# A change to a kernel

A Trainium2 kernel in raw Bass. Each change is traced through the code before it is run; then its result is given, and at the end why.

## The inputs

From the reference program:

~~~python
D_MODEL = 1024
BATCH = 1
SEQ = 256
DEPTH = 1
HEAD_DIM = 64
N_HEADS = D_MODEL // HEAD_DIM
N_HEADS_MOBA = N_HEADS // 2
N_HEADS_DIL = N_HEADS - N_HEADS_MOBA
MOBA_BLOCK = 256
MOBA_TOPK = 3
Q_BLOCK = 128
DILATED_BRANCHES = ((128, 1), (512, 4), (2048, 16))
D_FF = ((8 * D_MODEL // 3 + 255) // 256) * 256
ROPE_THETA = 10000.0
RMS_EPS = 1e-6
NEG_INF = -1e30
ATTN_SCALE = 1.0 / math.sqrt(HEAD_DIM)
kernel_name = "hybrid_moba_dilated_parallel_heads"
_drawn_inputs = setup_inputs
def setup_inputs(seed: int = 0) -> dict:
    key = jax.random.key(seed)
    ks = jax.random.split(key, 12)
    f32 = jnp.float32
    x = jax.random.normal(ks[0], (BATCH, SEQ, D_MODEL), f32)
    attn_norm = 1.0 + 0.02 * jax.random.normal(ks[1], (D_MODEL,), f32)
    w_in = jax.random.normal(ks[2], (D_MODEL, 3 * D_MODEL), f32) * D_MODEL ** -0.5
    moba_out_norm = 1.0 + 0.02 * jax.random.normal(ks[3], (N_HEADS_MOBA * HEAD_DIM,), f32)
    dil_out_norm = 1.0 + 0.02 * jax.random.normal(ks[4], (N_HEADS_DIL * HEAD_DIM,), f32)
    w_out = jax.random.normal(ks[5], (D_MODEL, D_MODEL), f32) * D_MODEL ** -0.5
    ffn_norm = 1.0 + 0.02 * jax.random.normal(ks[6], (D_MODEL,), f32)
    w_gate = jax.random.normal(ks[7], (D_MODEL, D_FF), f32) * D_MODEL ** -0.5
    w_up = jax.random.normal(ks[8], (D_MODEL, D_FF), f32) * D_MODEL ** -0.5
    w_down = jax.random.normal(ks[9], (D_FF, D_MODEL), f32) * D_FF ** -0.5
    final_norm = 1.0 + 0.02 * jax.random.normal(ks[10], (D_MODEL,), f32)
    return {"x": x, "attn_norm": attn_norm, "w_in": w_in,
            "moba_out_norm": moba_out_norm, "dil_out_norm": dil_out_norm,
            "w_out": w_out, "ffn_norm": ffn_norm, "w_gate": w_gate,
            "w_up": w_up, "w_down": w_down, "final_norm": final_norm}
def setup_inputs(seed=0):
    import zlib
    import numpy as np
    out = dict(_drawn_inputs(seed))
    spreads = {}
    factors = {'moba_out_norm': 5.565, 'dil_out_norm': 5.325, 'ffn_norm': 4.907, 'final_norm': 2.935}
    for name, (base, spread) in spreads.items():
        noise = np.random.default_rng([zlib.crc32(name.encode()), seed]).standard_normal(out[name].shape)
        drawn = base * np.exp(spread * noise) if base else spread * noise
        out[name] = __import__('jax').numpy.asarray(drawn.astype(out[name].dtype))
    for name, factor in factors.items():
        out[name] = (out[name] * factor).astype(out[name].dtype)
    return out
~~~

## The kernel

This version passes the check below. Parts that the changes do not touch are left out, as marked.

~~~python
import concourse.bass as bass
from concourse import mybir
from contextlib import ExitStack
SEQ, D_MODEL, HEAD_DIM, D_FF = 256, 1024, 64, 2816
EPS = 1e-6
MEAN_SCALE = D_MODEL ** -0.5
P = 128
SH = SEQ // P
KT = D_MODEL // P
NB = 512
GW = D_MODEL // 2
GH = GW // HEAD_DIM
# ... lines 13 to 15 left out
RING = 12
QUAD = 4
NQ = RING // QUAD
FC = 256
NCH = D_FF // FC
FT = FC // P
QKV_BLOCKS = 6 * KT
OUT_BLOCKS = KT * D_MODEL // NB
GU_BLOCKS = KT
DOWN_BLOCKS = FT * D_MODEL // NB
STEP_BLOCKS = GU_BLOCKS + DOWN_BLOCKS
# ... lines 27 to 30 left out
PAIRS = BLOCKS // 2
HR = (STEP1 + STEP_BLOCKS) // RING
HI0, LO0 = (STEP1 + RING - LAG_HI) // 2, (STEP1 + RING - LAG_LO) // 2
EARLY_HI = (RING + QUAD) // 2
# ... lines 35 to 84 stand in the diff
        return 0, [2 * i + r for i in range(4)], P
    return 1, [4 * (u - 1) + 2 * i + r for i in range(2)], SEQ
def build(nc, x, x_turned, weights, gains, final_norm, table, out):
    f32, f32r, bf16 = mybir.dt.float32, mybir.dt.float32r, mybir.dt.bfloat16
    ALU, ACT = mybir.AluOpType, mybir.ActivationFunctionType
    ctx = ExitStack()
    with ctx:
        def sb(name, shape, dt=f32):
# ... lines 93 to 112 stand in the diff
        qkT_hi = sb("qkT_hi", [P, 2, HPAIRS, SEQ], f32r)
# ... lines 114 to 146 stand in the diff
        first_sem = {b: raw_full[b // QUAD] if (b + n) % QUAD == 0 else sem(f"raw_first{b}")
                     for b, n in FIRST_LOADS.items()}
        in_gain = sem("in_gain")
        warm_ready = sem("warm_ready")
# ... lines 151 to 159 left out
        xt_hi = sem("xt_hi")
        xt_lo = sem("xt_lo")
        v_taken = sem("v_taken")
        rotary_ready = sem("rotary_ready")
# ... lines 164 to 170 stand in the diff
        qk_hi = sem("qk_hi")
        scored = sem("scored")
        max_ready = sem("max_ready")
        exp_done = sem("exp_done")
        valued = sem("valued")
        rsum_ready = sem("rsum_ready")
        o_ready = sem("o_ready")
        ot_hi = sem("ot_hi")
        ot_lo = sem("ot_lo")
# ... lines 180 to 188 left out
        in_h = sem("in_h")
# ... lines 190 to 200 left out
        def _(sp):
            def load_xT(j):
                sp.dma_start(xT[:, 2 * j:2 * j + 2, :], x_turned[:, 2 * j:2 * j + 2, :]).then_inc(in_xT[j], 16)
            def quad(q, pos):
                sp.dma_start(raw[:, pos * QUAD:(pos + 1) * QUAD, :].rearrange("p b n -> p (b n)"),
                             weights[bass.ds(q, 1), :, :].rearrange("q p n -> (q p) n")).then_inc(raw_full[pos], 16)
            load_xT(0)
            for b, full in FIRST_LOADS.items():
                n = b % QUAD
                sp.dma_start(raw[:, b:b + full, :].rearrange("p b n -> p (b n)"),
                             weights[b // QUAD, :, n * NB:(n + full) * NB]).then_inc(first_sem[b], 16)
                if b in (1, 2, 4):
                    load_xT((1, 2, 4).index(b) + 1)
            sp.wait_ge(lo_ready, 2)
            quad(NQ, 0)
            for s in range(SH):
                sp.dma_start(xs[:, s, :], x[0, s * P:(s + 1) * P, :]).then_inc(in_x[s], 16)
            sp.dma_start(tab[:, 0:C_MASK], table[:, 0:C_MASK]).then_inc(in_tab, 16)
            for pos in range(1, NQ):
                sp.wait_ge(lo_ready, 2 * pos + 2)
                quad(NQ + pos, pos)
            sp.dma_start(tab[:, C_MASK:C_END], table[:, C_MASK:C_END]).then_inc(in_mask, 16)
            def ring_quad(r, pos):
                sp.wait_ge(lo_ready, r * (RING // 2) + (2 * pos + 2 - RING // 2))
                quad(r * NQ + pos, pos)
# ... lines 226 to 239 stand in the diff
            ring_quad(HR, 2)
            with sp.Fori(1, BLOCKS // RING - HR) as c:
                ring_quad(c + HR, 0)
                place_squares(c)
                ring_quad(c + HR, 1)
                ring_quad(c + HR, 2)
            for q in range(BLOCKS // RING * NQ, BLOCKS // QUAD):
                sp.wait_ge(lo_ready, 2 * q - 4)
                quad(q, q % NQ)
            place_squares(NCH - 2)
            for s in range(SH):
                for n in range(2):
                    sp.wait_ge(*((fin_dve, 1) if (s, n) == (1, 0) else (fin_ready, s + n + 1)))
                    sp.dma_start(out[0, s * P:(s + 1) * P, n * NB:(n + 1) * NB],
                                 normed[:, s, n, :]).then_inc(out_sent, 16)
            sp.wait_ge(out_sent, 16 * 2 * SH)
        @block.tensor
        def _(pe):
# ... lines 258 to 262 left out
            def x_turn(j):
                dst = bank[4 + j]
                for a in range(2):
                    for s in range(SH):
                        kt = 2 * j + a
                        ins = pe.transpose(dst[:, a * SEQ + s * P:a * SEQ + (s + 1) * P],
                                           xs[:, s, kt * P:(kt + 1) * P], ident)
                ins.then_inc(xt_pe, 1)
            def item(it):
                kind = it[0]
                if kind == "turn":
                    _, g, qk_i, s = it
                    n = g * 4 + qk_i * 2 + s
                    if n == 0:
                        pe.wait_ge(in_tab, 16)
                    pe.wait_ge(rotated, n + 1)
# ... lines 279 to 291 stand in the diff
                    half, _, keys = attention_tile(2 * u)
                    for i in range(NB // keys):
                        for r in range(2):
                            head = attention_tile(2 * u + r)[1][i]
                            rows = slice(64 * r, 64 * r + 64)
                            dst = bank[4 + r][:, i * keys:(i + 1) * keys]
                            q_at = (rows, 0, head // 2, slice(half * P, (half + 1) * P))
                            k_at = (rows, 1, head // 2, slice(0, keys))
                            if u == 0:
                                ins = pe.matmul(dst, qkT_first[rows, 0, head // 2, :],
                                                qkT_first[rows, 1, head // 2, :], start=True, stop=True)
                                continue
                            pe.matmul(dst, qkT_hi[q_at], qkT_hi[k_at], start=True, stop=False)
# ... lines 305 to 326 stand in the diff
                    kb = keys // P
                    for i, head in enumerate(heads):
# ... lines 329 to 342 stand in the diff
                elif kind == "ffnturn":
# ... lines 344 to 350 stand in the diff
                if i < SINGLES:
                    pe.wait_ge(*((lo_ready, i // 2 + 1) if i % 2 else (lo_single, i // 2 + 1)))
                elif k % 2 == 0:
                    pe.wait_ge(lo_ready, i // 2 + 1)
# ... lines 355 to 362 stand in the diff
                                     k == 0, k == KT - 1)
                ins.then_inc(blk_done, 1)
            def out_block(i, s):
                t = i - QKV_BLOCKS
                g, n, kk = t // 8, t // 4 % 2, t % 4
                if s == 0 and kk % 2 == 0:
                    pe.wait_ge(lo_ready, i // 2 + 1)
                if n == 0 and kk == 0:
# ... lines 371 to 377 stand in the diff
                ins = three_pass(bank[2 * n + s][:], o_hi[:, k, cols], o_lo[:, k, cols], i % RING, kk == 0, kk == 3)
                if s == SH - 1:
                    ins.then_inc(blk_done, 1)
            pe.wait_ge(warm_ready, 1)
            for _ in range(WARM):
                pe.matmul(bank[7][:], warm[:, 0:P], warm[:], start=True, stop=True)
            for i in range(QKV_BLOCKS):
                qkv_block(i)
                for it in PLAN.get(i, []):
                    item(it)
            for i in range(QKV_BLOCKS, QKV_BLOCKS + OUT_BLOCKS // 2):
                for s in range(SH):
                    out_block(i, s)
                for it in PLAN.get(i, []):
                    item(it)
# ... lines 393 to 399 left out
            def gate_up(k, s, slot):
                cols = slice(s * P, (s + 1) * P)
                ins = three_pass(bank[4 + s][:], x_hi[:, k, cols], x_lo[:, k, cols], slot, k == 0, k == KT - 1)
                if s == SH - 1:
                    ins.then_inc(blk_done, 1)
                elif k == KT - 1:
                    ins.then_inc(gu_half, 1)
            def turn_last_hidden():
                pe.wait_ge(hid_ready, NCH * 2)
                pe.wait_ge(xt_lo, 2 * KT)
                for t in range(FT):
                    for s in range(SH):
                        ins = pe.transpose(bank[6][:, (t * SH + s) * P:(t * SH + s + 1) * P],
                                           hid[:, s, t * P:(t + 1) * P], ident)
                ins.then_inc(ht_pe, 1)
            def down(c, pair0, slot0, first, last):
                for t in range(FT):
# ... lines 417 to 419 left out
                    for n in range(2):
                        for s in range(SH):
                            ins = three_pass(bank[2 * n + s][:], h_hi[:, t * SH + s, :], h_lo[:, t * SH + s, :],
                                             slot0 + 2 * t + n, first and t == 0, False)
                        ins.then_inc(blk_done, 1)
# ... lines 425 to 437 left out
            def first_chunk(k, s):
                if s == 0:
                    if k % 2 == 0:
                        pe.wait_ge(lo_ready, FFN0 // 2 + k // 2 + 1)
                    pe.wait_ge(xt_lo, KT + k + 1)
                if k == 0 and s == 1:
                    pe.wait_ge(xt_lo, KT + 4)
                gate_up(k, s, (FFN0 + k) % RING)
            pe.wait_ge(xt_lo, KT + 2)
# ... lines 447 to 462 left out
            for s in range(SH):
                for n in range(2):
                    for t in range(FT):
                        cols = slice((t * SH + s) * P, (t * SH + s + 1) * P)
                        ins = three_pass(bank[2 * n + s][:], hidden_last[0][:, cols], hidden_last[1][:, cols],
                                         2 * t + n, False, t == FT - 1)
                    ins.then_inc(blk_done, 1)
        @block.scalar
        def _(act):
            act.dma_start(gain[:], gains[:, :]).then_inc(in_gain, 16)
            act.wait_ge(warm_ready, 1)
            act.activation(warm_out[:, 0:1], warm[:, 0:1], ACT.Exp)
            def split_hi(slot, pos, quad_round, done):
                if quad_round is not None:
                    act.wait_ge(raw_full[pos], quad_round)
                if done is not None:
                    act.wait_ge(blk_done, done)
                act.activation(w_hi[:, slot:slot + 2, :], raw[:, slot:slot + 2, :], ACT.Copy).then_inc(hi_ready, 1)
            def split_single(b):
                if b in first_sem:
                    act.wait_ge(first_sem[b], 16)
                act.activation(w_hi[:, b, :], raw[:, b, :], ACT.Copy).then_inc(hi_ready if b % 2 else hi_single, 1)
# ... lines 485 to 491 left out
            def ffn_turn(n):
                act.wait_ge(xt_pe, n + 1)
                for a in range(2):
                    k = 2 * n + a
                    act.activation(x_hi[:, k, :], bank[4 + n][:, a * SEQ:(a + 1) * SEQ], ACT.Copy,
                                   scale=gain[:, G_FFN + k:G_FFN + k + 1]).then_inc(xt_hi, 1)
# ... lines 498 to 505 left out
            for k in range(KT):
                if k % 2 == 0:
                    act.wait_ge(in_xT[k // 2], 16)
                act.activation(x_hi[:, k, :], xT[:, k, :], ACT.Copy,
                               scale=gain[:, G_ATTN + k:G_ATTN + k + 1]).then_inc(xt_hi, 1)
# ... lines 511 to 513 left out
            for s in range(SH):
                act.wait_ge(in_x[s], 16)
                sum_squares(xs[:, s, :], D_MODEL, ssq[:, s:s + 1])
            def residual_squares(n):
                for s in range(SH):
                    act.wait_ge(res_done, 4 + 2 * n + s + 1)
                    sum_squares(xs[:, s, n * NB:(n + 1) * NB], NB, (ssq2 if n else ssq)[:, 6 + s:7 + s],
                                MEAN_SCALE)
# ... lines 522 to 529 stand in the diff
                        act.activation(vals[:, g, s, :], bank[2 * (j % 2) + s][:], ACT.Copy,
                                       scale=rstd[:, s:s + 1]).then_inc(v_taken, 1)
                elif kind == "turn":
                    _, g, qk_i, s = it
                    act.wait_ge(turned, g * 4 + qk_i * 2 + s + 1)
                    if g:
                        act.wait_ge(scored, 3)
                    src = bank[TURN_BANK[qk_i][s]][:].rearrange("p (h s) -> p h s", h=HPAIRS)
                    scale = 1.0 if qk_i else HEAD_DIM ** -0.5
                    if s == 0:
                        act.activation(qkT_first[:, qk_i, :, :], src, ACT.Copy, scale=scale).then_inc(qk_first, 1)
                        act.wait_ge(qk_first, 2 * g + qk_i + 1)
                        src, scale = qkT_first[:, qk_i, :, :], 1.0
                    act.activation(qkT_hi[:, qk_i, :, s * P:(s + 1) * P], src, ACT.Copy, scale=scale).then_inc(qk_hi, 1)
                elif kind == "score":
                    _, g, u = it
                    for t in (2 * u, 2 * u + 1):
                        half, heads, keys = attention_tile(t)
                        T = g * SC_TILES + t
                        act.wait_ge(max_ready, T + 1)
                        for i, head in enumerate(heads):
                            piece = probs[:, T % 4, i * keys:(i + 1) * keys]
                            ins = act.activation(piece, piece, ACT.Exp, bias=neg_max[:, g, half, head:head + 1],
                                                 scale=-1.0, accum_out=sums[:, g, half, head:head + 1])
                        ins.then_inc(exp_done, 1)
                elif kind == "oturn":
# ... lines 556 to 564 stand in the diff
                    ffn_turn(it[1])
            for i in range(FFN0):
                for it in PLAN.get(i, []):
                    if it[0] == "oturn":
                        act.wait_ge(o_ready, it[1] * 2 + it[2] + 1)
                    item(it)
                if i % 2 and (i - 1 + RING - LAG_HI) // 2 >= EARLY_HI:
                    split_pair((i - 1 + RING - LAG_HI) // 2)
            def gated(c, done, first, halves=range(SH)):
                if first:
                    act.wait_ge(rstd_ready, rstd_count["ffn"])
                for s in halves:
                    act.wait_ge(*((blk_done, done) if s else (gu_half, c + 1)))
                    if not first:
                        act.wait_ge(hid_ready, c * 2 + (s - 1))
                    act.activation(silu[:, s, :], bank[4 + s][:, 0:FC], ACT.Silu,
                                   scale=rstd[:, 6 + s:7 + s]).then_inc(silu_done, 1)
            def hidden_hi(c):
                act.wait_ge(in_h, c * 16 * JS + 16 * JS)
                act.activation(hidden[0], placed, ACT.Copy).then_inc(ht_hi, 1)
            def last_hidden_hi():
                act.wait_ge(ht_pe, 1)
                act.activation(hidden_last[0], bank[6][:], ACT.Copy).then_inc(ht_hi, 1)
# ... lines 588 to 597 left out
            act.dma_start(gain_out[:], final_norm.partition_broadcast(P)).then_inc(in_gout, 16)
# ... lines 599 to 615 left out
            def finish(s, n):
                act.wait_ge(rstd_ready, rstd_count["final"] + s)
                act.wait_ge(gained, 2 * s + n + 1)
                act.activation(normed[:, s, n, :], normed[:, s, n, :], ACT.Copy,
                               scale=rstd[:, 8 + s:9 + s]).then_inc(fin_ready, 1)
# ... lines 621 to 629 left out
        def _(dve):
            dve.memset(warm[:], 0.0).then_inc(warm_ready, 1)
            def split_lo(slot, ready):
                dve.wait_ge(hi_ready, ready)
                dve.tensor_tensor(w_lo[:, slot:slot + 2, :], raw[:, slot:slot + 2, :],
                                  w_hi[:, slot:slot + 2, :].bitcast(f32), ALU.subtract).then_inc(lo_ready, 1)
            def split_pair(p):
                split_lo(2 * p % RING, p + 1)
            def ffn_turn(n):
                dve.wait_ge(xt_hi, KT + 2 * n + 2)
                for a in range(2):
                    k = 2 * n + a
                    dve.scalar_tensor_tensor(x_lo[:, k, :], bank[4 + n][:, a * SEQ:(a + 1) * SEQ],
                                             gain[:, G_FFN + k:G_FFN + k + 1], x_hi[:, k, :].bitcast(f32),
                                             ALU.mult, ALU.subtract).then_inc(xt_lo, 1)
            for k in range(KT):
                dve.wait_ge(xt_hi, k + 1)
                dve.scalar_tensor_tensor(x_lo[:, k, :], xT[:, k, :], gain[:, G_ATTN + k:G_ATTN + k + 1],
                                         x_hi[:, k, :].bitcast(f32), ALU.mult, ALU.subtract).then_inc(xt_lo, 1)
                dve.wait_ge(*((hi_ready, k // 2 + 1) if k % 2 else (hi_single, k // 2 + 1)))
                dve.tensor_tensor(w_lo[:, k, :], raw[:, k, :], w_hi[:, k, :].bitcast(f32),
# ... lines 651 to 657 stand in the diff
                dve.wait_ge(blk_done, j * KT + KT)
                if g == w == 0:
                    dve.wait_ge(rotary_ready, s + 1)
                if n:
                    dve.wait_ge(rotated, n)
                dve.tensor_tensor(rope_a[:].rearrange("p (h d) -> p h d", h=GH), src,
                                  cos.unsqueeze(1).to_broadcast([P, GH, HEAD_DIM]), ALU.mult).then_inc(rope_mul, 1)
                dve.tensor_tensor(rope_b[:].rearrange("p (h a d) -> p h a d", h=GH, a=2), swapped,
                                  sin.rearrange("p (a d) -> p a d", a=2).unsqueeze(1)
                                  .to_broadcast([P, GH, 2, HEAD_DIM // 2]), ALU.mult).then_inc(rope_mul, 1)
                dve.wait_ge(rope_mul, 2 * n + 2)
                if g:
                    dve.wait_ge(turned, 2 * w + s + 1)
                dve.tensor_tensor(rot[:, w, s, :], rope_a[:], rope_b[:], ALU.add).then_inc(rotated, 1)
# ... lines 672 to 685 stand in the diff
                    dve.wait_ge(qk_hi, g * 4 + qk_i * 2 + s + 1)
                    if s == 0:
                        dve.tensor_tensor(qkT_lo[at], qkT_first[:, qk_i, :, :], qkT_hi[at].bitcast(f32),
                                          ALU.subtract).then_inc(qk_lo, 1)
                    else:
                        dve.scalar_tensor_tensor(qkT_lo[at], bank[TURN_BANK[qk_i][s]][:].rearrange(
                            "p (h s) -> p h s", h=HPAIRS), 1.0 if qk_i else HEAD_DIM ** -0.5,
                            qkT_hi[at].bitcast(f32), ALU.mult, ALU.subtract).then_inc(qk_lo, 1)
                elif kind == "score":
                    _, g, u = it
                    if it == ("score", 0, 0):
                        dve.wait_ge(in_mask, 16)
                    dve.wait_ge(scored, g * 3 + u + 1)
                    for t in (2 * u, 2 * u + 1):
# ... lines 700 to 707 stand in the diff
                                out=probs[:, T % 4, i * keys:(i + 1) * keys],
                                in0=bank[4 + t % 2][:, i * keys:(i + 1) * keys], in1=tab[:, m0:m0 + keys],
# ... lines 710 to 749 stand in the diff
                    for s in range(SH):
                        dve.wait_ge(rstd_ready, rstd_count[f"o{g}{s}"])
                        if g:
                            dve.wait_ge(res_done, 2 * n + s + 1)
                        cols = xs[:, s, n * NB:(n + 1) * NB]
                        dve.scalar_tensor_tensor(cols, bank[2 * n + s][:], rstd[:, 2 + 2 * g + s:3 + 2 * g + s], cols,
                                                 ALU.mult, ALU.add).then_inc(res_done, 1)
                elif kind == "ffnturn":
                    ffn_turn(it[1])
            for i in range(FFN0):
                for it in PLAN.get(i, []):
                    item(it)
                if i % 2 and (i - 1 + RING - LAG_LO) // 2 >= SINGLES // 2:
                    split_pair((i - 1 + RING - LAG_LO) // 2)
            def multiply(c, halves=range(SH), first=False):
                for s in halves:
                    dve.wait_ge(silu_done, c * 2 + (s + 1))
                    if not first:
                        dve.wait_ge(hid_turned, c * 2 + (s - 1))
                    dve.scalar_tensor_tensor(hid[:, s, :], bank[4 + s][:, FC:2 * FC], rstd[:, 6 + s:7 + s],
                                             silu[:, s, :], ALU.mult, ALU.mult).then_inc(hid_ready, 1)
# ... lines 771 to 778 stand in the diff
                dve.wait_ge(ht_hi, c + 1)
                dve.tensor_tensor(hidden[1], placed, hidden[0].bitcast(f32), ALU.subtract).then_inc(ht_lo, 1)
            def last_hidden_lo():
                dve.wait_ge(ht_hi, NCH)
                dve.tensor_tensor(hidden_last[1], bank[6][:], hidden_last[0].bitcast(f32),
                                  ALU.subtract).then_inc(ht_lo, 1)
            split_pair(36)
            item(("ffnturn", 2))
            item(("ffnturn", 3))
            split_pair(37)
            split_pair(38)
            multiply(0, [0], first=True)
            split_pair(39)
            multiply(0, [1], first=True)
            turn_squares(0, first=True)
# ... lines 794 to 810 left out
            def with_gain(s, n):
                dve.wait_ge(res_done, 8 + 2 * s + n + 1)
                dve.tensor_tensor(normed[:, s, n, :], xs[:, s, n * NB:(n + 1) * NB],
                                  gain_out[:, n * NB:(n + 1) * NB], ALU.mult).then_inc(gained, 1)
            dve.wait_ge(in_gout, 16)
            for s in range(SH):
                for n in range(2):
                    cols = xs[:, s, n * NB:(n + 1) * NB]
                    dve.wait_ge(blk_done, BLOCKS - 4 + 2 * s + n + 1)
                    dve.tensor_tensor(cols, bank[2 * n + s][:], cols, ALU.add).then_inc(res_done, 1)
# ... lines 821 to 826 left out
            dve.tensor_scalar(normed[:, 1, 0, :], normed[:, 1, 0, :], rstd[:, 9:10], None, ALU.mult).then_inc(fin_dve, 1)
        @block.gpsimd
        def _(pool):
# ... lines 830 to 832 left out
            def link(ins):
                made[0] += 1
                ins.then_inc(msq_step, 1)
                pool.wait_ge(msq_step, made[0])
            def inverse_rms(cols, width, squares):
                pool.wait_ge(sq_done, squares)
# ... lines 839 to 841 left out
            def inverse_rms_of_parts(cols, first, second):
                c = slice(*cols)
                pool.wait_ge(sq_done, first)
# ... lines 845 to 854 left out
def kernel(**inputs):
# ... lines 856 to 860 left out
    inv_freq = np.float32(10000.0) ** (-np.arange(0, HEAD_DIM, 2, dtype=np.float32) / np.float32(HEAD_DIM))
    ang = np.arange(SEQ, dtype=np.float32)[:, None] * inv_freq[None, :].astype(np.float32)
    half = HEAD_DIM // 2
    for s in range(SH):
        a = ang[s * P:(s + 1) * P]
        c0 = C_ROPE + s * 2 * HEAD_DIM
        s0 = c0 + HEAD_DIM
        table[:, c0:c0 + half] = table[:, c0 + half:c0 + HEAD_DIM] = np.cos(a)
        table[:, s0 + half:s0 + HEAD_DIM] = np.sin(a)
        table[:, s0:s0 + half] = -np.sin(a)
    t, k = np.arange(SEQ)[:, None], np.arange(SEQ)[None, :]
    rel = t - k
    seen = [(rel >= 0).astype(int), sum(((rel >= 0) & (rel <= w) & (rel % d == 0)).astype(int)
                                        for w, d in ((128, 1), (512, 4), (2048, 16)))]
# ... lines 875 to 880 stand in the diff
    get = {n: np.ascontiguousarray(a) for n, a in inputs.items()}
# ... lines 882 to 889 stand in the diff
            loads += quads(get["w_out"][g * GW:(g + 1) * GW, n * NB:(n + 1) * NB].reshape(4, P, NB))
    def gate_up(c):
        cols = np.arange(c * FC, (c + 1) * FC)
        if c < NCH - 1:
            cols = cols.reshape(FT, SQ, JS).transpose(2, 0, 1).reshape(-1)
        return quads(np.concatenate([get["w_gate"][:, cols], get["w_up"][:, cols]], axis=1).reshape(KT, P, NB))
    def down(c):
        w = get["w_down"][c * FC:(c + 1) * FC].reshape(FT, P, 2, NB).transpose(0, 2, 1, 3)
        return quads(w.reshape(FT * 2, P, NB))
# ... lines 899 to 902 left out
    x = get["x"]
    x_turned = x[0].T.reshape(KT, P, SEQ).transpose(1, 0, 2)
# ... lines 905 to 915 left out
~~~

## The check

Each version is built for the chip and then run in the instruction-level simulator with its race detector on. The run must end, and the outputs must be finite and agree with the reference within bounds. A version can fail by a data race, a semaphore race, a deadlock, NaN or inf, wrong values, a read of memory that it has not written, or a refusal by the build. The simulator fills memory that was never written with NaN and refuses most reads of bytes that still belong to an earlier tile.

## Change 1, to the kernel above

~~~diff
--- before.py
+++ after.py
@@ -35,50 +35,55 @@
 FIRST_LOADS = {0: 1, 1: 1, 2: 2, 4: 2, 6: 2, 8: 2, 10: 2}
 TURN_BANK = (4, 5), (4, 7)
 SC_TILES = 6
+QKV_ORDER = (0, 0), (0, 1), (1, 0), (1, 1), (0, 2), (1, 2)
+QKV_AT = {gw: n for n, gw in enumerate(QKV_ORDER)}
+LANDINGS, PT_SLOTS = 2, 4
 SQ = 32
 JS = P // SQ
 C_ID, C_ROPE, C_MASK = 0, P, P + 2 * SH * HEAD_DIM
 MASK_W = P + SEQ
 C_END = C_MASK + 2 * MASK_W
 G_ATTN, G_MIX, G_FFN, G_END = 0, KT, 2 * KT, 3 * KT
+FRONT_W = 480
 PLAN = {
-    9: [("rope", 0, 0)],
-    11: [("rope", 0, 1)],
-    15: [("turn", 0, 0, 0), ("rope", 1, 0)],
+    9: [("rope", 0, 0, 0)],
+    11: [("rope", 0, 0, 1)],
+    15: [("turn", 0, 0, 0), ("rope", 0, 1, 0)],
     16: [("turn", 0, 0, 1)],
-    17: [("rope", 1, 1)],
+    17: [("rope", 0, 1, 1)],
     20: [("turn", 0, 1, 0)],
     21: [("turn", 0, 1, 1)],
     22: [("score", 0, 0)],
-    25: [("probs", 0, 0), ("take", 2)],
-    26: [("score", 0, 1), ("probs", 0, 1)],
-    27: [("values", 0, 0), ("probs", 0, 2)],
-    28: [("score", 0, 2)],
-    29: [("values", 0, 1), ("probs", 0, 3)],
-    30: [("values", 0, 2), ("probs", 0, 4)],
-    31: [("values", 0, 3), ("rope", 3, 0), ("values", 0, 4), ("probs", 0, 5)],
-    32: [("values", 0, 5), ("oturn", 0, 0)],
-    33: [("rope", 3, 1)],
-    35: [("oturn", 0, 1)],
-    37: [("turn", 1, 0, 0), ("turn", 1, 0, 1)],
-    40: [("rope", 4, 0)],
-    41: [("rope", 4, 1)],
-    43: [("turn", 1, 1, 0)],
-    44: [("turn", 1, 1, 1), ("score", 1, 0)],
-    47: [("probs", 1, 0), ("take", 5), ("score", 1, 1)],
-    49: [("probs", 1, 1), ("score", 1, 2), ("values", 1, 0), ("probs", 1, 2)],
-    50: [("values", 1, 1), ("probs", 1, 3), ("residual", 0)],
-    51: [("values", 1, 2), ("probs", 1, 4)],
-    52: [("values", 1, 3), ("oturn", 1, 0)],
-    53: [("probs", 1, 5)],
-    54: [("values", 1, 4), ("values", 1, 5)],
+    25: [("score", 0, 1), ("rope", 1, 0, 0)],
+    26: [("squares", 0, 0), ("squares", 0, 1)],
+    27: [("rope", 1, 0, 1)],
+    28: [("score", 0, 2), ("squares", 0, 2), ("squares", 0, 3)],
+    30: [("squares", 0, 4), ("squares", 0, 5), ("place", 0, 0), ("place", 0, 1)],
+    32: [("turn", 1, 0, 0), ("turn", 1, 0, 1)],
+    33: [("rope", 1, 1, 0), ("place", 0, 2)],
+    35: [("rope", 1, 1, 1), ("place", 0, 3)],
+    37: [("turn", 1, 1, 0)],
+    38: [("turn", 1, 1, 1)],
+    39: [("score", 1, 0)],
+    40: [("take", 0)],
+    41: [("score", 1, 1), ("values", 0, 0), ("values", 0, 1), ("place", 0, 4), ("place", 0, 5)],
+    42: [("squares", 1, 0), ("squares", 1, 1)],
+    43: [("values", 0, 2), ("values", 0, 3), ("oturn", 0, 0), ("place", 1, 0), ("place", 1, 1)],
+    44: [("values", 0, 4), ("values", 0, 5), ("score", 1, 2), ("squares", 1, 2), ("squares", 1, 3)],
+    46: [("oturn", 0, 1), ("squares", 1, 4), ("squares", 1, 5), ("place", 1, 2), ("place", 1, 3)],
+    48: [("take", 1)],
+    49: [("place", 1, 4), ("place", 1, 5)],
+    50: [("values", 1, 0), ("values", 1, 1)],
+    51: [("residual", 0)],
+    52: [("values", 1, 2), ("values", 1, 3), ("oturn", 1, 0)],
+    53: [("values", 1, 4), ("values", 1, 5)],
     55: [("oturn", 1, 1)],
     56: [("residual", 1)],
     59: [("residual", 2)],
     60: [("ffnturn", 0), ("ffnturn", 1), ("residual", 3)],
 }
 STEPS = [(i, item) for i in range(FFN0) for item in PLAN.get(i, [])]
-BANK6 = {item: n for n, item in enumerate(item for _, item in STEPS if item[0] in ("probs", "oturn"))}
+PLACE = {(3, 1): (0, 1), (3, 2): (2, 3), (4, 0): (4, 5), (5, 0): (6, 7), (5, 1): (8, 9), (5, 2): (10, 11)}
 def attention_tile(u_tile):
     u, r = u_tile // 2, u_tile % 2
     if u == 0:
@@ -93,20 +98,21 @@
             return ctx.enter_context(nc.sbuf_tensor(name, shape, dt))
         def sem(name):
             return ctx.enter_context(nc.semaphore(name))
+        sb("front", [P, FRONT_W])
         raw = sb("raw", [P, RING, NB])
         w_hi = sb("w_hi", [P, RING, NB], f32r)
         w_lo = sb("w_lo", [P, RING, NB], f32r)
-        xs = sb("xs", [P, SH, D_MODEL])
-        tab = sb("tab", [P, C_END])
-        gain = sb("gain", [P, G_END])
-        gain_out = sb("gain_out", [P, D_MODEL])
-        scaled = sb("scaled", [P, 2, NB])
         x_hi = sb("x_hi", [P, KT, SEQ], f32r)
         x_lo = sb("x_lo", [P, KT, SEQ], f32r)
         o_hi = sb("o_hi", [P, KT, SEQ], f32r)
         o_lo = sb("o_lo", [P, KT, SEQ], f32r)
+        h_hi = sb("h_hi", [P, FT * SH, P], f32r)
+        h_lo = sb("h_lo", [P, FT * SH, P], f32r)
+        hid = sb("hid", [P, SH, FC])
+        silu = sb("silu", [P, SH, FC])
+        xs = sb("xs", [P, SH, D_MODEL])
+        gain_out = sb("gain_out", [P, D_MODEL])
         rot = sb("rot", [P, 2, SH, GW])
-        rotary = sb("rotary", [P, SH, 2 * HEAD_DIM])
         rope_a = sb("rope_a", [P, GW])
         rope_b = sb("rope_b", [P, GW])
         vals = sb("vals", [P, 2, SH, GW])
@@ -114,33 +120,34 @@
         qkT_lo = sb("qkT_lo", [P, 2, HPAIRS, SEQ], f32r)
         qkT_first = sb("qkT_first", [P, 2, HPAIRS, P])
         probs = sb("probs", [P, 4, NB])
-        probsT = sb("probsT", [P, 2, NB])
+        landed = sb("landed", [P, LANDINGS, JS, NB // JS])
+        probsT = sb("probsT", [P, PT_SLOTS, NB])
+        p_squares = sb("p_squares", [P, 2, JS, NB // JS])
         o_sb = sb("o_sb", [P, 2, SH, GW])
-        normed = rot[:]
-        xT = o_sb[:].rearrange("p g s (a t) -> p (g s a) t", t=SEQ)
+        junk = sb("junk", [P, D_MODEL], bf16)
+        warm = sb("warm", [P, NB], bf16)
+        rotary = sb("rotary", [P, SH, 2 * HEAD_DIM])
+        tab = sb("tab", [P, C_END])
         neg_max = sb("neg_max", [P, 2, SH, GH])
         sums = sb("sums", [P, 2, SH, GH])
         rsums = sb("rsums", [P, 2, SH, GH])
-        warm = sb("warm", [P, NB], bf16)
+        gain = sb("gain", [P, G_END])
         warm_out = sb("warm_out", [P, 2])
-        junk = sb("junk", [P, D_MODEL], bf16)
-        silu = sb("silu", [P, SH, FC])
-        hid = sb("hid", [P, SH, FC])
-        squares = sb("squares", [P, JS, FT * SH * SQ])
-        h_turned = sb("h_turned", [P, JS, FT * SH * SQ])
-        h_hi = sb("h_hi", [P, FT * SH, P], f32r)
-        h_lo = sb("h_lo", [P, FT * SH, P], f32r)
         ssq = sb("ssq", [P, 10])
         ssq2 = sb("ssq2", [P, 10])
         msq = sb("msq", [P, 10])
         rstd = sb("rstd", [P, 10])
         neg_half = sb("neg_half", [P, 10])
+        normed = rot[:]
+        squares, h_turned = p_squares[:, 0, :, :], landed[:, 0, :, :]
+        xT = o_sb[:].rearrange("p g s (a t) -> p (g s a) t", t=SEQ)
         bank = [ctx.enter_context(nc.psum_tensor(f"bank{i}", [P, NB], f32)) for i in range(8)]
         hidden = [h[:].rearrange("p x (i b) -> p x i b", b=SQ) for h in (h_hi, h_lo)]
-        placed = h_turned[:].rearrange("p i (x b) -> p x i b", b=SQ)
-        turned_out = squares[:].rearrange("p j (t s b) -> p (j t) s b", t=FT, s=SH)
+        placed = h_turned.rearrange("p i (x b) -> p x i b", b=SQ)
+        turned_out = squares.rearrange("p j (t s b) -> p (j t) s b", t=FT, s=SH)
         hidden_last = (o_hi[:, 0:FT, :].rearrange("p a s -> p (a s)"), o_lo[:, 0:FT, :].rearrange("p a s -> p (a s)"))
         ident = tab[:, C_ID:C_ID + P]
+        ident_ja = ident.rearrange("p (a j) -> p j a", j=JS)
         raw_full = [sem(f"raw_full{i}") for i in range(NQ)]
         in_x = [sem(f"in_x{s}") for s in range(SH)]
         in_xT = [sem(f"in_xT{j}") for j in range(KT // 2)]
@@ -164,7 +171,9 @@
         rope_mul = sem("rope_mul")
         rotated = sem("rotated")
         b6_full = sem("b6_full")
-        b6_free = sem("b6_free")
+        p_turned = sem("p_turned")
+        in_p = sem("in_p")
+        p_placed = sem("p_placed")
         turned = sem("turned")
         qk_first = sem("qk_first")
         qk_lo = sem("qk_lo")
@@ -226,14 +235,23 @@
             def place_squares(c):
                 sp.wait_ge(hid_turned, c * SH + SH)
                 if isinstance(c, int) and c == 0:
-                    pass
+                    sp.wait_ge(p_placed, 2 * SC_TILES)
                 else:
                     sp.wait_ge(ht_lo, c)
                 for i in range(JS):
                     sp.dma_start(h_turned[:, i, :], squares[i * SQ:(i + 1) * SQ, :, :]).then_inc(in_h, 16)
-            with sp.Fori(2, HR) as r:
+            def place_probs(T):
+                sp.wait_ge(p_turned, T + 1)
+                if T >= LANDINGS:
+                    sp.wait_ge(p_placed, T - LANDINGS + 1)
+                for i in range(JS):
+                    sp.dma_start(landed[:, T % LANDINGS, i, :],
+                                 p_squares[i * SQ:(i + 1) * SQ, T % 2, :, :]).then_inc(in_p, 16)
+            for r in range(2, HR):
                 for pos in range(NQ):
                     ring_quad(r, pos)
+                    for T in PLACE.get((r, pos), ()):
+                        place_probs(T)
             ring_quad(HR, 0)
             ring_quad(HR, 1)
             place_squares(0)
@@ -279,13 +297,16 @@
                     if (qk_i, s) == (1, 0):
                         pe.wait_ge(qk_first, 2 * g + 1)
                     elif g:
-                        pe.wait_ge(*((o_ready, 2 * g) if qk_i else (max_ready, SC_TILES)))
+                        pe.wait_ge(*((qk_lo, 4) if qk_i else (max_ready, SC_TILES)))
                     for p in range(HPAIRS):
-                        ins = pe.transpose(bank[TURN_BANK[qk_i][s]][:, p * P:(p + 1) * P], rot[:, qk_i, s, p * P:(p + 1) * P], ident)
+                        ins = pe.transpose(bank[TURN_BANK[qk_i][s]][:, p * P:(p + 1) * P],
+                                           rot[:, qk_i, s, p * P:(p + 1) * P], ident_ja if qk_i else ident)
                     ins.then_inc(turned, 1)
                 elif kind == "score":
                     _, g, u = it
                     pe.wait_ge(*((qk_lo, g * 4 + 4) if u else (qk_first, 2 * g + 2)))
+                    if u == 0:
+                        pe.wait_ge(qk_lo, g * 4 + 2)
                     done = (g * 3 + u) * 2
                     if done:
                         pe.wait_ge(max_ready, done)
@@ -305,22 +326,13 @@
                             pe.matmul(dst, qkT_hi[q_at], qkT_lo[k_at], start=False, stop=False)
                             ins = pe.matmul(dst, qkT_lo[q_at], qkT_hi[k_at], start=False, stop=True)
                     ins.then_inc(scored, 1)
-                elif kind == "probs":
-                    _, g, t = it
-                    T = g * SC_TILES + t
-                    pe.wait_ge(exp_done, T + 1)
-                    if BANK6[it]:
-                        pe.wait_ge(b6_free, BANK6[it])
-                    for i in range(NB // P):
-                        ins = pe.transpose(bank[6][:, i * P:(i + 1) * P], probs[:, T % 4, i * P:(i + 1) * P], ident)
-                    ins.then_inc(b6_full, 1)
                 elif kind == "values":
                     _, g, t = it
                     T = g * SC_TILES + t
                     half, heads, keys = attention_tile(t)
-                    pe.wait_ge(b6_free, BANK6[("probs", g, t)] + 1)
+                    pe.wait_ge(p_placed, T + 1)
                     if t == 0:
-                        pe.wait_ge(qk_lo, g * 4 + 4)
+                        pe.wait_ge(qk_lo, 8)
                         pe.wait_ge(v_taken, 2 * g + 2)
                     if t in (0, 2) and T:
                         pe.wait_ge(o_ready, g * 2 + half)
@@ -329,14 +341,15 @@
                         for b in range(kb):
                             at = (i * kb + b) * P
                             ins = pe.matmul(bank[7][:, head * HEAD_DIM:(head + 1) * HEAD_DIM],
-                                            probsT[:, T % 2, at:at + P],
+                                            probsT[:, T % PT_SLOTS, at:at + P],
                                             vals[:, g, b, head * HEAD_DIM:(head + 1) * HEAD_DIM],
                                             start=(b == 0), stop=(b == kb - 1))
                     ins.then_inc(valued, 1)
                 elif kind == "oturn":
                     _, g, s = it
                     pe.wait_ge(o_ready, g * 2 + s + 1)
-                    pe.wait_ge(b6_free, BANK6[it])
+                    if g * 2 + s:
+                        pe.wait_ge(ot_lo, g * 2 + s)
                     for k in range(KT // 2):
                         ins = pe.transpose(bank[6][:, k * P:(k + 1) * P], o_sb[:, g, s, k * P:(k + 1) * P], ident)
                     ins.then_inc(b6_full, 1)
@@ -344,7 +357,7 @@
                     n = it[1]
                     pe.wait_ge(res_done, 6 + 2 * (n // 2))
                     if n == 2:
-                        pe.wait_ge(b6_free, len(BANK6))
+                        pe.wait_ge(ot_lo, 4)
                     x_turn(n)
             def qkv_block(i):
                 j, k = i // KT, i % KT
@@ -355,8 +368,7 @@
                 if j == 0:
                     pe.wait_ge(xt_lo, k + 1)
                 if j >= 2 and k == 0:
-                    g, w = (j - 2) // 3, (j - 2) % 3
-                    pe.wait_ge(*((v_taken, 2 * g + 2) if w == 2 else (rope_mul, 8 * g + 4 * w + 4)))
+                    pe.wait_ge(rope_mul, 4 * (j - 2) + 4)
                 for s in range(SH):
                     cols = slice(s * P, (s + 1) * P)
                     ins = three_pass(bank[2 * (j % 2) + s][:], x_hi[:, k, cols], x_lo[:, k, cols], i % RING,
@@ -371,7 +383,7 @@
                     pe.wait_ge(ot_lo, 2 * g + s + 1)
                 if kk == 0:
                     if g == 0:
-                        pe.wait_ge(*((v_taken, 2 + s + 1) if n else (rope_mul, 12 + 2 * s + 2)))
+                        pe.wait_ge(v_taken, 2 * n + s + 1)
                     else:
                         pe.wait_ge(res_done, 2 * n + s + 1)
                 k, cols = g * 4 + kk, slice(s * P, (s + 1) * P)
@@ -522,8 +534,8 @@
             def item(it):
                 kind = it[0]
                 if kind == "take":
-                    j = it[1]
-                    g = j // 3
+                    g = it[1]
+                    j = QKV_AT[g, 2]
                     act.wait_ge(blk_done, j * KT + KT)
                     act.wait_ge(rstd_ready, rstd_count["attn"])
                     for s in range(SH):
@@ -556,9 +568,30 @@
                     _, g, s = it
                     n = g * 2 + s
                     sum_squares(o_sb[:, g, s, :], GW, ssq[:, 2 + n:3 + n])
-                    act.wait_ge(b6_free, BANK6[it] + 1)
-                    act.activation(o_hi[:, g * 4:g * 4 + 4, s * P:(s + 1) * P],
-                                   scaled[:, n % 2, :].rearrange("p (k s) -> p k s", k=4), ACT.Copy).then_inc(ot_hi, 1)
+                    act.wait_ge(b6_full, n + 1)
+                    for k in range(KT // 2):
+                        col = G_MIX + 4 * g + k
+                        ins = act.activation(o_hi[:, g * 4 + k, s * P:(s + 1) * P], bank[6][:, k * P:(k + 1) * P],
+                                             ACT.Copy, scale=gain[:, col:col + 1])
+                    ins.then_inc(ot_hi, 1)
+                elif kind == "place":
+                    T = it[1] * SC_TILES + it[2]
+                    act.wait_ge(in_p, (T + 1) * 16 * JS)
+                    if T >= PT_SLOTS:
+                        act.wait_ge(valued, T - PT_SLOTS + 1)
+                    act.activation(probsT[:, T % PT_SLOTS, :].rearrange("p (x i b) -> p x i b", i=JS, b=SQ),
+                                   landed[:, T % LANDINGS, :, :].rearrange("p i (x b) -> p x i b", b=SQ),
+                                   ACT.Copy).then_inc(p_placed, 1)
+                elif kind == "values" and it[2] in (1, SC_TILES - 1):
+                    _, g, t = it
+                    half = attention_tile(t)[0]
+                    act.wait_ge(valued, g * SC_TILES + t + 1)
+                    act.wait_ge(rsum_ready, g * 2 + half + 1)
+                    for head in range(GH):
+                        at = slice(head * HEAD_DIM, (head + 1) * HEAD_DIM)
+                        ins = act.activation(o_sb[:, g, half, at], bank[7][:, at], ACT.Copy,
+                                             scale=rsums[:, g, half, head:head + 1])
+                    ins.then_inc(o_ready, 1)
                 elif kind == "residual" and it[1] == 2:
                     residual_squares(0)
                 elif kind == "ffnturn":
@@ -651,7 +684,7 @@
                                   ALU.subtract).then_inc(lo_ready if k % 2 else lo_single, 1)
             def rotate(g, w, s):
                 n = g * 4 + w * 2 + s
-                j = 3 * g + w
+                j = QKV_AT[g, w]
                 src = bank[2 * (j % 2) + s][:].rearrange("p (h d) -> p h d", h=GH)
                 swapped = bank[2 * (j % 2) + s][:].rearrange("p (h a d) -> p h a d", h=GH, a=2)[:, :, ::-1, :]
                 cos, sin = rotary[:, s, 0:HEAD_DIM], rotary[:, s, HEAD_DIM:2 * HEAD_DIM]
@@ -672,14 +705,14 @@
             def item(it):
                 kind = it[0]
                 if kind == "rope":
-                    if it == ("rope", 0, 0):
+                    if it == ("rope", 0, 0, 0):
                         dve.wait_ge(in_tab, 16)
                         dve.wait_ge(rstd_ready, rstd_count["attn"])
                         for s in range(SH):
                             c = C_ROPE + s * 2 * HEAD_DIM
                             dve.tensor_scalar(rotary[:, s, :], tab[:, c:c + 2 * HEAD_DIM], rstd[:, s:s + 1], None,
                                               ALU.mult).then_inc(rotary_ready, 1)
-                    rotate(it[1] // 3, it[1] % 3, it[2])
+                    rotate(*it[1:])
                 elif kind == "turn":
                     _, g, qk_i, s = it
                     at = (slice(None), qk_i, slice(None), slice(s * P, (s + 1) * P))
@@ -700,8 +733,7 @@
                         half, heads, keys = attention_tile(t)
                         T = g * SC_TILES + t
                         if T >= 4:
-                            old = (("probs", 0, T - 4) if T - 4 < SC_TILES else ("probs", 1, T - 4 - SC_TILES))
-                            dve.wait_ge(b6_full, BANK6[old] + 1)
+                            dve.wait_ge(p_turned, T - 3)
                         m0 = C_MASK + g * MASK_W + half * P
                         for i, head in enumerate(heads):
                             ins = dve.tensor_tensor_reduce(
@@ -710,40 +742,27 @@
                                 scale=-1.0, scalar=3.0e38, op0=ALU.add, op1=ALU.min,
                                 accum_out=neg_max[:, g, half, head:head + 1])
                         ins.then_inc(max_ready, 1)
-                elif kind == "probs":
+                elif kind == "squares":
                     T = it[1] * SC_TILES + it[2]
-                    dve.wait_ge(b6_full, BANK6[it] + 1)
+                    dve.wait_ge(exp_done, T + 1)
                     if T >= 2:
-                        dve.wait_ge(valued, T - 1)
-                    dve.tensor_copy(probsT[:, T % 2, :], bank[6][:]).then_inc(b6_free, 1)
+                        dve.wait_ge(in_p, (T - 1) * 16 * JS)
+                    dve.transpose(p_squares[:, T % 2, :, :].rearrange("p j (x b) -> p x j b", b=SQ),
+                                  probs[:, T % 4, :].rearrange("p (x j a) -> p x j a", j=JS, a=SQ)).then_inc(p_turned, 1)
                 elif kind == "values" and it[2] in (1, SC_TILES - 1):
                     _, g, t = it
                     half = attention_tile(t)[0]
-                    n = g * 2 + half
                     dve.wait_ge(exp_done, g * SC_TILES + t + 1)
                     dve.reciprocal(rsums[:, g, half, :], sums[:, g, half, :]).then_inc(rsum_ready, 1)
-                    dve.wait_ge(valued, g * SC_TILES + t + 1)
-                    dve.wait_ge(rsum_ready, n + 1)
-                    dve.tensor_tensor(o_sb[:, g, half, :].rearrange("p (h d) -> p h d", h=GH),
-                                      bank[7][:].rearrange("p (h d) -> p h d", h=GH),
-                                      rsums[:, g, half, :].unsqueeze(2).to_broadcast([P, GH, HEAD_DIM]),
-                                      ALU.mult).then_inc(o_ready, 1)
                 elif kind == "oturn":
                     _, g, s = it
-                    n = g * 2 + s
-                    col = G_MIX + 4 * g
-                    dve.wait_ge(b6_full, BANK6[it] + 1)
-                    if n >= 2:
-                        dve.wait_ge(ot_lo, n - 1)
-                    dve.tensor_tensor(scaled[:, n % 2, :].rearrange("p (k s) -> p k s", k=4),
-                                      bank[6][:].rearrange("p (k s) -> p k s", k=4),
-                                      gain[:, col:col + 4].unsqueeze(2).to_broadcast([P, 4, P]),
-                                      ALU.mult).then_inc(b6_free, 1)
-                    dve.wait_ge(ot_hi, n + 1)
-                    dve.tensor_tensor(o_lo[:, g * 4:g * 4 + 4, s * P:(s + 1) * P],
-                                      scaled[:, n % 2, :].rearrange("p (k s) -> p k s", k=4),
-                                      o_hi[:, g * 4:g * 4 + 4, s * P:(s + 1) * P].bitcast(f32),
-                                      ALU.subtract).then_inc(ot_lo, 1)
+                    dve.wait_ge(ot_hi, g * 2 + s + 1)
+                    for k in range(KT // 2):
+                        col = G_MIX + 4 * g + k
+                        at = (slice(None), g * 4 + k, slice(s * P, (s + 1) * P))
+                        ins = dve.scalar_tensor_tensor(o_lo[at], bank[6][:, k * P:(k + 1) * P], gain[:, col:col + 1],
+                                                       o_hi[at].bitcast(f32), ALU.mult, ALU.subtract)
+                    ins.then_inc(ot_lo, 1)
                 elif kind == "residual":
                     g, n = it[1] // 2, it[1] % 2
                     dve.wait_ge(blk_done, QKV_BLOCKS + 8 * g + 4 * n + 4)
@@ -771,8 +790,8 @@
             def turn_squares(c, first=False):
                 for s in range(SH):
                     dve.wait_ge(hid_ready, c * 2 + (s + 1))
-                    if s == 0 and not first:
-                        dve.wait_ge(in_h, c * 16 * JS)
+                    if s == 0:
+                        dve.wait_ge(*((in_p, 2 * SC_TILES * 16 * JS) if first else (in_h, c * 16 * JS)))
                     dve.transpose(turned_out[:, :, s, :], hid[:, s, :].rearrange("p (x a) -> p x a", a=SQ)
                                   ).then_inc(hid_turned, 1)
             def hidden_lo(c):
@@ -875,6 +894,7 @@
     for g in range(2):
         m = np.where(seen[g] > 0, np.log(np.maximum(seen[g], 1)), -1e30).astype(np.float32)
         m0 = C_MASK + g * MASK_W
+        m = m.reshape(SEQ, SH, SQ, JS).transpose(0, 1, 3, 2).reshape(SEQ, SEQ)
         table[:, m0:m0 + P] = m[:P, :P]
         table[:, m0 + P:m0 + MASK_W] = m[P:, :]
     nc = bacc.Bacc("TRN2", target_bir_lowering=False, num_devices=1)
@@ -882,8 +902,8 @@
     def quads(w):
         return [np.concatenate(list(w[i:i + QUAD]), axis=1) for i in range(0, len(w), QUAD)]
     loads = []
-    for j in range(6):
-        c0 = (j % 3) * D_MODEL + (j // 3) * GW
+    for g, w in QKV_ORDER:
+        c0 = w * D_MODEL + g * GW
         loads += quads(get["w_in"][:, c0:c0 + NB].reshape(KT, P, NB))
     for g in range(2):
         for n in range(2):
~~~

### Trace

1. The diff, in order.
 - Constants and `PLAN`: block order becomes `QKV_ORDER`; items `squares` and `place` replace `probs`; `PLACE` ties tiles to ring loads.
 - Buffers: `front`, `landed` (2 slots), `p_squares` (2 slots) and a 4-slot `probsT` are new; `scaled` is dropped; `squares` and `h_turned` become views of slot 0.
 - `ident_ja`; semaphores `p_turned`, `in_p`, `p_placed` replace `b6_free`.
 - SP: `place_probs`, and the first hidden chunk waits `p_placed`.
 - PE: `turn`, `score`, `values`, `oturn`, `ffnturn`, `qkv_block`, `out_block` waits.
 - ACT: `take`, `oturn`, `place`, `values`.
 - DVE: `rotate`, `score`, `squares`, `values`, `oturn`, `turn_squares`.
 - Host: mask columns permuted, weights reordered.

2. Space in bytes. raw and w: 73728. x and o: 32768. h: 4096. hid, silu: 4096. xs 8192, gain_out 4096, rot 8192, rope 4096, vals 8192, qkT hi/lo 16384, first 4096, probs 8192, landed 4096, probsT 8192, p_squares 4096, o_sb 8192, junk 2048, warm 1024, rotary 1024, tab 4608, small ones about 690, front 1920. The sum is about 212020 against about 208 KiB (the Trainium skill's SBUF page). It fits, with room for small padding.

3. Is the key order consistent? `ident_ja` gives column j*32+a the key 4a+j. The mask reshape `(SEQ, SH, SQ, JS)` with j before a does the same. The block transpose yields p_squares[32i+a, j, 32x+b] = probs[32i+b, 128x+32j+a]. The DMA reads (a, j) in order into partition 4a+j, so `landed` holds natural keys. The copy puts query 32i+b at 128x+32i+b. `vals` keeps natural keys. The values agree.

4. Block order and banks. `QKV_AT` gives j = 0,1 (q0,k0), 2,3 (q1,k1), 4,5 (v0,v1). `rope_mul` at 4(j-2)+4 is 4, 8, 12, 16, and DVE rotates n = 0..7 in that order. `out_block` waits `v_taken` 2n+s+1; banks 0,1 held v0 and 2,3 held v1. This closes.

5. Banks 4, 5 and 7. Score u = 0 overwrites banks 4 and 5; the added `qk_lo, g * 4 + 2` covers the DVE read of bank 5, and `qk_first` covers bank 4. `values` at t = 0 waits `qk_lo, 8`, so both key turns have left bank 7. Turn (1,1,1) waits `qk_lo, 4`. Bank 6 now carries only `oturn`, guarded by `ot_lo`; ACT reads before DVE through `ot_hi`. No conflict is found.

6. Buffer reuse. `probs` slot T%4 is rewritten after `p_turned, T - 3`, which means transpose T-4 is complete. `probsT` slot T%4 waits `valued, T - 3`. `landed` slot T%2 waits `p_placed, T - 1`. These counts name the right tile, each from one engine in order.

7. `in_p` is incremented by DMAs. `place_probs(T)` issues four, each `.then_inc(in_p, 16)`, 64 a tile. Consumers: ACT `place` waits `(T + 1) * 16 * JS`; DVE `squares` waits `(T - 1) * 16 * JS`; DVE `turn_squares` with `first` waits `2 * SC_TILES * 16 * JS`. Question: can a later tile's increments meet an earlier tile's wait? `(3, 1): (0, 1)` issues tiles 0 and 1 back to back. Tile 1 waits only `p_turned >= 2`; since 1 < LANDINGS there is no `p_placed` wait. So eight DMAs, 128 counts, may be in flight.

8. ACT's first `place` waits `in_p >= 64`, and DVE's `squares` for T = 2 also waits 64. Neither SP wait holds tile 1 until tile 0 has landed. The Trainium skill's DMA page says that one issuing engine's DMAs do not complete in FIFO order, and that two in flight on one semaphore let later completions fill an earlier count. Three DMAs of tile 0 plus one of tile 1 also give 64. ACT could then read an unlanded quarter of `landed[:, 0]`, and DVE could overwrite `p_squares` slot 0 while a DMA reads it.

9. Does a middle tile repeat it? Tile 5 waits `p_placed >= 4`, which tile 4 does not need to have met, so tiles 4 and 5 are in flight against the wait of 320. By contrast `in_h` admits chunk c only after `ht_lo >= c`, so the earlier increments are all in and its wait takes the whole total. The x loads use one semaphore each. The sharing is open.

10. Hang check on SP. `ring_quad(5, 1)` waits `lo_ready` 30 - 2 = 28, which needs DVE `split_pair(27)`. `LAG_LO` is in left-out lines, but the DVE loop, taking FFN0 as 64 (48 + 16), ends at i = 63 and the next printed call is `split_pair(36)`. Consecutive pairs thus require (74 - LAG_LO)//2 = 35, so the lag is 3 or 4 and pair 27 comes at i = 47.

11. Tiles 8 and 9 are issued after `ring_quad(5, 1)`. At i = 46 DVE runs `squares` for T = 10, waiting `in_p >= 9*64 = 576`; tiles 0 to 7 supply 512. DVE at 46 then waits on SP, which waits for DVE at 47. On the inferred lag this is a cycle. It comes long after the waits of step 8, and it leans on constants not printed.

12. Earlier tiles under the same test: T = 8 at i = 44 needs tile 6, after `ring_quad(5, 0)`, `lo_ready` 26, pair 25 at i = 43; this passes. T = 4 at i = 30 needs tile 2, `lo_ready` 18, also passed. So execution does reach the shared waits of step 8 first.

13. Operand legality: `place` copies SBUF to SBUF on ACT, the transposes work in SBUF on 32-square f32 blocks, and ACT reads PSUM with a per-partition scale. `ident_ja` is a strided moving operand; the Trainium skill does not say it is refused.

14. Weighing. The unordered increments on `in_p` need no unseen constant and appear at the first placed tiles. The likely cycle at i = 46 follows later and is the alternative if the detector orders DMAs of one queue. The forecast is a semaphore race on `in_p`.

Verdict before the run: it fails with a semaphore race (chance of passing: 10 in 100).

### Result

The version failed with a semaphore race.

~~~text
SemaphoreRace: DVE (I-1915) waits for semaphore $132 in_p >= 64, which can be met by SP (I-84) (incremented it to 16), SP (I-85) (incremented it to 32), SP (I-86) (incremented it to 48), SP (I-87) (incremented it to 64) and also by SP (I-89) (incremented it to 80), SP (I-90) (incremented it to 96), SP (I-91) (incremented it to 112), SP (I-92) (incremented it to 128): on hardware the wait may pass after either.
~~~

## Trying a fix

Step 8 found it: DVE's squares for T = 2 waits in_p >= 64. SP (I-84) to (I-87) are tile 0, SP (I-89) to (I-92) tile 1. Each landing slot needs its own semaphore. Step 11's likely cycle is mended in PLACE.

~~~diff
--- before.py
+++ after.py
@@ -84,5 +84,5 @@
 }
 STEPS = [(i, item) for i in range(FFN0) for item in PLAN.get(i, [])]
-PLACE = {(3, 1): (0, 1), (3, 2): (2, 3), (4, 0): (4, 5), (5, 0): (6, 7), (5, 1): (8, 9), (5, 2): (10, 11)}
+PLACE = {(3, 1): (0, 1), (3, 2): (2, 3), (4, 0): (4, 5), (4, 2): (6, 7), (5, 0): (8, 9), (5, 1): (10, 11)}
 def attention_tile(u_tile):
     u, r = u_tile // 2, u_tile % 2
@@ -173,5 +173,5 @@
         b6_full = sem("b6_full")
         p_turned = sem("p_turned")
-        in_p = sem("in_p")
+        in_p = [sem(f"in_p{k}") for k in range(LANDINGS)]
         p_placed = sem("p_placed")
         turned = sem("turned")
@@ -247,5 +247,5 @@
                 for i in range(JS):
                     sp.dma_start(landed[:, T % LANDINGS, i, :],
-                                 p_squares[i * SQ:(i + 1) * SQ, T % 2, :, :]).then_inc(in_p, 16)
+                                 p_squares[i * SQ:(i + 1) * SQ, T % 2, :, :]).then_inc(in_p[T % LANDINGS], 16)
             for r in range(2, HR):
                 for pos in range(NQ):
@@ -577,5 +577,5 @@
                 elif kind == "place":
                     T = it[1] * SC_TILES + it[2]
-                    act.wait_ge(in_p, (T + 1) * 16 * JS)
+                    act.wait_ge(in_p[T % LANDINGS], (T // LANDINGS + 1) * 16 * JS)
                     if T >= PT_SLOTS:
                         act.wait_ge(valued, T - PT_SLOTS + 1)
@@ -747,5 +747,5 @@
                     dve.wait_ge(exp_done, T + 1)
                     if T >= 2:
-                        dve.wait_ge(in_p, (T - 1) * 16 * JS)
+                        dve.wait_ge(in_p[T % LANDINGS], T // LANDINGS * 16 * JS)
                     dve.transpose(p_squares[:, T % 2, :, :].rearrange("p j (x b) -> p x j b", b=SQ),
                                   probs[:, T % 4, :].rearrange("p (x j a) -> p x j a", j=JS, a=SQ)).then_inc(p_turned, 1)
@@ -792,5 +792,5 @@
                     dve.wait_ge(hid_ready, c * 2 + (s + 1))
                     if s == 0:
-                        dve.wait_ge(*((in_p, 2 * SC_TILES * 16 * JS) if first else (in_h, c * 16 * JS)))
+                        dve.wait_ge(*((in_p[0], SC_TILES * 16 * JS) if first else (in_h, c * 16 * JS)))
                     dve.transpose(turned_out[:, :, s, :], hid[:, s, :].rearrange("p (x a) -> p x a", a=SQ)
                                   ).then_inc(hid_turned, 1)
~~~

Tile T + 2 is issued only after p_placed >= T + 1, so each per-slot wait takes a whole total. The last wait needs only slot 0, six tiles of 64, since squares is that slot. Placing tiles 6 to 11 one or more quads earlier makes squares T = 10 independent of lo_ready 28. The remaining risk is a hang through an unprinted lag, or a fault in buffers or values that the race hid. Chance of passing: 80 in 100.

The patched version passed the check.

The run confirms the per-slot `in_p` waits and the new `PLACE` in the simulator; the patched version was not run on a chip. The semaphore split cures the reported race. The `PLACE` hunk was not tested alone and rests on step 11's inferred lag. It also adds an order on SP: `ring_quad(5, 0)` now stands behind tiles 6 and 7, so behind `p_turned` 8 and `p_placed` 6. `in_h` needs no such mending.

## Why change 1 failed

The rule that decides the case is in the Trainium skill's DMA page: completion is not FIFO per issuing engine, so DMAs in flight together for two slots that are waited for one by one need separate semaphores; the four of one tile may share one when the wait takes their whole total. Before the change no DMA moved `probs`: PE transposed them into bank 6 and DVE copied them to `probsT`, under `b6_full` and `b6_free`. On a chip ACT's `place` could also read `landed` before it is full.

The trace in hindsight. Steps 7 and 8 decided it, with the right cause and the very wait in the message. One sentence of step 5 is false: bank 6 does not carry only `oturn`, since `x_turn(2)` writes `bank[4 + j]` and `turn_last_hidden` writes `bank[6]`; `ffnturn` 2 waits `ot_lo, 4`, so its finding of no conflict is not upset. The first result settles that the detector does not order the completion increments of these DMAs of one queue, the doubt left in step 14. The cycle of steps 10 and 11 was not run; it rests on the inferred `FFN0` and `LAG_LO`, but its counts hold: 576 needed, 512 supplied by tiles 0 to 7, with tile 8 behind `lo_ready` 28. The patched version avoids it, since `PLACE` issues tile 8 after `ring_quad(5, 0)`, behind `lo_ready` 26. Step 13's doubt about `ident_ja` closes for the build: the patched version leaves that operand as it was.

To carry over. When a change adds DMAs for several buffer slots on one counting semaphore, check whether the next slot's DMAs can start before the awaited ones have all landed; if they can, the count does not say which slot is full.
